# A change to a kernel

A Trainium2 kernel in raw Bass. Each change is traced through the code before it is run; then its result is given, and at the end why.

## The inputs

From the reference program:

~~~python
D_MODEL = 1024
BATCH = 1
SEQ = 1024
DEPTH = 1
D_MIX = D_MODEL
M_HEADS = 4
M_DH = 96
M_W = M_HEADS * M_DH
M_CHUNK = 64
M_CONV = 4
A_HEADS = 6
A_KV = 2
A_DH = 64
A_W = A_HEADS * A_DH
A_KVW = A_KV * A_DH
WINDOW = 128
S_HEADS = 4
S_DH = 64
S_W = S_HEADS * S_DH
S_BLOCK = 128
EPS = 1e-6
SPLITS = (M_W, M_W, M_HEADS, M_HEADS, M_W,
          A_W, A_KVW, A_KVW, A_W,
          S_W, S_W, S_W, S_W)
N_IN = int(sum(SPLITS))
OFFSETS = tuple(int(o) for o in np.cumsum(SPLITS)[:-1])
DEPTH_2 = 2
N_EVEN = (DEPTH_2 + 1) // 2
N_ODD = DEPTH_2 // 2
NSA_HEADS = 8
HEAD_DIM = 64
KV_GROUPS = 2
HEADS_PER_GROUP = NSA_HEADS // KV_GROUPS
N_BRANCH = 3
CMP_BLOCK = 32
CMP_STRIDE = 16
CMP_HIDDEN = 128
SEL_BLOCK = 64
SEL_TOPK = 8
WINDOW_2 = 512
Q_BLOCK = 128
FORCE_BONUS = 1e4
NEG = -1e30
POOL_WIDTH = D_MODEL // 2
POOL_WINDOWS = (2, 4, 8, 16)
POOL_GROUPS = len(POOL_WINDOWS)
POOL_GROUP_DIM = POOL_WIDTH // POOL_GROUPS
NSA_WIDTH = NSA_HEADS * HEAD_DIM
CONV_WIDTH = 31
def setup_inputs(seed=0):
    out = dict(first_inputs(seed))
    for name, value in second_inputs(seed + 1).items():
        if name != "x":
            out[name + "_2"] = value
    return out
def setup_inputs(seed=0):
    import zlib
    import numpy as np
    out = dict(_drawn_inputs(seed))
    spreads = {}
    factors = {'g_post': 2.948,
     'm_conv_b': 6.396,
     'm_b_i': 64.0,
     'm_norm_g': 4.623,
     'm_skip': 7.615,
     'a_sinks': 43.937,
     'cmp_pos_k_2': 29.645,
     'conv_b_pw1_2': 6.078,
     'conv_b_dw_2': 3.332,
     'conv_ln_b_2': 6.388,
     'conv_b_pw2_2': 3.951,
     'cmp_pos_v_2': 3.131}
    for name, (base, spread) in spreads.items():
        noise = np.random.default_rng([zlib.crc32(name.encode()), seed]).standard_normal(out[name].shape)
        drawn = base * np.exp(spread * noise) if base else spread * noise
        out[name] = __import__('jax').numpy.asarray(drawn.astype(out[name].dtype))
    for name, factor in factors.items():
        out[name] = (out[name] * factor).astype(out[name].dtype)
    return out
~~~

## The kernel

This version passes the check below. Parts that the changes do not touch are left out, as marked.

~~~python
import concourse.bass as bass
from concourse import mybir
from contextlib import ExitStack
F32 = mybir.dt.float32
F32R = mybir.dt.float32r
ALU = mybir.AluOpType
ACT = mybir.ActivationFunctionType
AX = mybir.AxisListType
P = 128
S = 1024
D = 1024
KC = D // P
TB = S // P
EPS = 1e-6
LN_EPS = 1e-5
NEG = -1e30
BIGF = 3e38
M_H, M_D, M_CONV = 4, 96, 4
M_W = M_H * M_D
A_H, A_D, A_W, A_KVW = 6, 64, 384, 128
S_H, S_D, S_W = 4, 64, 256
C_MU, C_MVG, C_MZ = 0, M_W, 2 * M_W + 2 * M_H
C_AQ = C_MZ + M_W
C_AK = C_AQ + A_W
C_AZ = C_AK + 2 * A_KVW
C_SQ = C_AZ + A_W
C_SK, C_SV, C_SZ = C_SQ + S_W, C_SQ + 2 * S_W, C_SQ + 3 * S_W
VGW = M_W + 2 * M_H
N_H, N_G, N_D = 8, 2, 64
N_CMP = 63
FF = 2816
FC = FF // P
CONV_W = 31
GC = 256
G_N = FF // GC
G_T = 3 * G_N
SLOT = KC * VGW
(V_C, V_BMOD, V_GPRE, V_GPOST, V_MIX, V_FFN, V_BPW1, V_BDW, V_LNG, V_LNB, V_BPW2) = (
    0, 8, 32, 40, 48, 64, 80, 96, 104, 112, 120)
V_WDW, V_FINAL = 128, 376
V_CW, V_CB, V_NG, V_SKIP, V_PS = 384, 400, 404, 408, 412
V_POS = 416
N_COLS = 448
# ... lines 44 to 47 left out
def build(nc, x, c, w_mod, b_mod, g_pre, g_post, w_in, m_conv_w, m_conv_b, m_wq, m_wk, m_b_i, m_b_f,
# ... lines 49 to 53 left out
    with ExitStack() as ctx:
        def sb(name, shape):
            return ctx.enter_context(nc.sbuf_tensor(name, shape, F32))
        def sem(name):
            return ctx.enter_context(nc.semaphore(name))
        xt = sb("xt", [P, KC, S])
        ring = sb("ring", [P, 2, SLOT])
        sc = sb("sc", [P, 4, S])
        cols = sb("cols", [P, N_COLS])
        ident = sb("ident", [P, P])
        ones = sb("ones", [P, P])
        with ExitStack() as other:
            ht = other.enter_context(nc.sbuf_tensor("ht", [P, KC, S], F32))
            big = other.enter_context(nc.sbuf_tensor("big", [P, FC * S], F32))
            dists = other.enter_context(nc.sbuf_tensor("dists", [P, S + 640], F32))
            tri = other.enter_context(nc.sbuf_tensor("tri", [P, P], F32))
        h_part = [ctx.enter_context(nc.sbuf_tensor("h_" + part_, [P, KC, S], F32R)) for part_ in ("high", "low")]
        w_part = [ctx.enter_context(nc.sbuf_tensor("w_" + part_, [P, 2, KC * GC], F32R)) for part_ in ("high", "low")]
        act_part = [ctx.enter_context(nc.sbuf_tensor("act_" + part_, [P, 2, 2, S], F32R)) for part_ in ("high", "low")]
        PASSES = ((0, 0), (1, 0), (0, 1))
# ... lines 74 to 78 left out
        ps = ctx.enter_context(nc.psum_tensor("ps", [P, 4096], F32))
        def bank(b, n=1):
            return ps[:, 512 * b:512 * (b + n)]
        def part(a, shape=None, parts=P):
            n = 1
            for s_ in shape:
                n *= s_
            v = big[0:parts, a:a + n]
            if len(shape) == 2:
                return v.rearrange("p (a b) -> p a b", a=shape[0])
            if len(shape) == 3:
                return v.rearrange("p (a b c) -> p a b c", a=shape[0], b=shape[1])
            return v
# ... lines 92 to 133 left out
        cdist = part(21060, (TB, N_CMP))
        force = part(21568, (TB, 16))
        imp = part(21696, (16 * 6,))
        psum_p = part(21792, (2, 68))
        w2s = misc[:, 64:192].rearrange("p (w d) -> p w d", w=2)
        pw_rc = part(22064, (16,))
        zp = part(0, (KC, S + CONV_W - 1))
        zc = part(8432, (KC, S))
        tap_diag = sc[:, :, :].rearrange("p a b -> p (a b)")[:, 0:CONV_W * P].rearrange("p (t n) -> p t n", t=CONV_W)
        sg = part(16624, (S,))
        ptmp = part(17648, (S,))
        s = Signals()
        s.w_used = sem("w_used")
        s.par_in = sem("par_in")
        s.x_in = sem("x_in")
        s.small_in = sem("small_in")
        s.const_ok = sem("const_ok")
# ... lines 151 to 165 left out
        s.w_split = sem("w_split")
        s.act_hi = sem("act_hi")
        s.act_ready = sem("act_ready")
        s.pad_ok = sem("pad_ok")
        s.diag_ok = sem("diag_ok")
        s.conv_out = sem("conv_out")
        s.zc_ok_pe = sem("zc_ok_pe")
        s.zc_ok = sem("zc_ok")
        s.zc_ok_pool = sem("zc_ok_pool")
        s.g_out = sem("g_out")
        s.dve_chain = sem("dve_chain")
        s.act_chain = sem("act_chain")
        s.pool_chain = sem("pool_chain")
        s.gate_out = sem("gate_out")
        s.gate_free = sem("gate_free")
        s.up_out = sem("up_out")
        s.up_free = sem("up_free")
# ... lines 183 to 235 left out
        T_IN = len(tiles)
        tiles += [6, 2, 1, 1, 2, 1, 1, 1, 1]
        T_QK = len(tiles)
        tiles += [2]
        T_OUT = len(tiles)
        tiles += [2] * 4
        T_NIN = len(tiles)
        NIN_TILES = "kv_c w1 q q w1 k v u u".split()
        tiles += [{"kv_c": 1, "w1": 1, "q": 4, "k": 2, "v": 2, "u": 1}[kind] for kind in NIN_TILES]
        T_POOL = len(tiles)
        tiles += [1]
        T_MIX = len(tiles)
        tiles += [1] * 4
        T_F = []
# ... lines 250 to 256 left out
        def freed(t):
            split_before = sum(max(0, min(G_T, t - 1 - t0)) for t0 in T_F)
            if any(t0 <= t - 2 < t0 + G_T for t0 in T_F):
                return s.w_split, split_before
            return s.w_used, t - 1 - split_before
        def slot(t, parts=P):
            return ring[0:parts, t % 2, :]
        def tile_of(t, k, n):
            return slot(t)[:, 0:k * n].rearrange("p (k n) -> p k n", k=k)
        win_v = w_in[0].rearrange("(k p) n -> p k n", p=P)
        nin_v = nsa_w_in_2[0].rearrange("(k p) n -> p k n", p=P)
        STAGES = ("loaded attention_in attended mlstm_in mlstm_rows mlstm_qk mlstm_scanned mlstm_out "
                  "y_1 x_1 mixer_in mixer_attended mixer_turned x_2 x_3 convolved conv_normed x_4 x_5").split()
        def stage(eng, name):
            eng.drain().then_inc(s.stage_end, 1)
            eng.wait_ge(s.stage_end, 4 * (STAGES.index(name) + 1))
        J_IN = 0
        J_IN2 = J_IN + 3 + 3 + 3 + 2 + 4 + 2
        J_OUT = J_IN2 + 4 + 4 + 4
        J_NIN = J_OUT + 8
        J_MIX = J_NIN + 2 + 4 + 2 + 4 + 4
        J_PW2 = J_MIX + 8
        def a_slope(h):
            return 2.0 ** (-8.0 * (h + 1) / A_H)
        def n_slope(h):
            return 2.0 ** (-(h + 1))
        def unit(kind, i, h, q, k, w, v, dist=None, slope=1.0, gate=None, g=0, first=True, last=True):
            un = Unit()
            un.kind, un.i, un.h, un.q, un.k, un.w, un.v = kind, i, h, q, k, w, v
            un.dist, un.slope, un.gate, un.g = dist, slope, gate, g
            un.block = ("swa", "stick").index(kind) * TB + i if kind in ("swa", "stick") else 2 * TB + i
            un.first, un.last = first, last
            return un
        def rows_of(half):
            return slice(64 * half, 64 * half + 64)
# ... lines 292 to 328 left out
        N_SWA = len(swa_units)
        N_FIRST = N_SWA + len(stick_units)
        LAG, LAG_STICK = 2, 3
        N_PAR = 21
        N_F, N_PW = (0, FC + KC), FC
        N_A = (0, FC)
        N_DOWN = (8, 8 + 8 * G_N)
        LAST = 1 + 3 * (G_N - 1) + 1
        POOL_CONV, PE_CONV = (0, 3), 5
        VECTOR_CONV = [n for n in range(KC) if n not in POOL_CONV and n != PE_CONV]
        H_MUL = {0: 0, 3: 8, 5: 16, 6: 24}
        H_OK = {0: 0, 2: 8, 3: 16, 4: 24, 5: 32, 6: 40, 7: 48}
        def weights_row(n):
            return (first_rows if n < N_FIRST else second_rows)[:, n % 4, :]
        def block_end(units, i):
            return i == len(units) - 1 or units[i + 1].i != units[i].i
# ... lines 345 to 347 left out
            def load(dst, src, arrived):
                sp.dma_start(dst, src).then_inc(arrived, 16)
# ... lines 350 to 352 left out
            def rows(v, n, w=P):
                return v.rearrange("(a b) -> a b", b=w)
# ... lines 355 to 384 left out
            def tile(t, *pairs):
                if t >= 2:
                    sp.wait_ge(*freed(t))
                for dst, src in pairs:
                    load(dst, src, w_ready[t % 2])
            def joined(t, src, pieces):
                w, at, pairs = tile_of(t, KC, sum(n for _, n in pieces)), 0, []
                for c0, n in pieces:
                    pairs.append((w[:, :, at:at + n], src[:, :, c0:c0 + n]))
                    at += n
                tile(t, *pairs)
# ... lines 396 to 482 left out
        def _(pe):
            mm = pe.matmul
            def need(t):
                pe.wait_ge(w_ready[t % 2], arrives[t])
            def group(j):
                if j >= 2:
                    pe.wait_ge(g_free[j % 2], j // 2)
                return bank(2 * (j % 2), 2)
            def feature_chunk(j, w, kk, src, m, norm=None):
                o = group(j)
                for half in range(2):
                    for k in range(kk):
                        if norm is not None and half == 0:
                            pe.wait_ge(s.h_ok, H_OK[norm] + k + 1)
                        last = mm(o[0:m, 512 * half:512 * half + 512], w(k), src(k)[:, 512 * half:512 * half + 512],
                                  start=k == 0, stop=k == kk - 1)
                last.then_inc(s.g_out, 1)
            def used():
                pe.drain().then_inc(s.w_used, 1)
# ... lines 502 to 515 left out
            def norm_sum(n):
                pe.wait_ge(s.sq_used, 8 * n + 8)
                for half in range(2):
                    last = mm(bank(6 + half), ones[:, :], sc[:, 2, 512 * half:512 * half + 512], start=True, stop=True)
                last.then_inc(s.sum_done, 1)
# ... lines 521 to 528 left out
            def wide(t, n, c0, m, count, norm=None):
                w = tile_of(t, KC, n)
                for i in range(count):
                    feature_chunk(j[0], lambda k: w[:, k, c0 + m * i:c0 + m * i + m], KC, hs, m,
                                  norm if i == 0 else None)
                    j[0] += 1
            def tokens(t, n, c0, m, per, stride):
                w = tile_of(t, KC, n)
                for i in range(TB // per):
                    o = group(j[0])
                    for b in range(per):
                        for k in range(KC):
                            last = mm(o[:, stride * b:stride * b + m], ht[:, k, P * (per * i + b):P * (per * i + b) + P],
                                      w[:, k, c0:c0 + m], start=k == 0, stop=k == KC - 1)
                    last.then_inc(s.g_out, 1)
                    j[0] += 1
# ... lines 545 to 551 left out
            def attention(units, n0, lag):
                N = len(units)
# ... lines 554 to 692 left out
            def compressed_tokens(kv):
                for g in range(2):
                    pe.wait_ge(s.cmp_hid, 2 * kv + g + 1)
                    if kv:
                        pe.wait_ge(s.cmp_copied, g + 1)
                    o = (3584, 3136)[g]
                    if kv == 0:
                        last = mm(ps[0:64, o:o + N_CMP], w2s[:, 0, :], hid[:, g, 0:N_CMP], start=True, stop=True)
                    else:
                        last = mm(ps[0:N_CMP, o:o + 64], hid[:, g, 0:N_CMP], w2s[:, 1, :], start=True, stop=True)
                    last.then_inc(s.cmp_h2, 1)
# ... lines 704 to 733 left out
            stage(pe, "mixer_turned")
            def product(t0, j0, norm=None, src=hs):
                for i in range(4):
                    t = t0 + i
                    need(t)
                    w = tile_of(t, KC, 256)
                    for m in range(2):
                        feature_chunk(j0 + 2 * i + m, lambda k: w[:, k, P * m:P * m + P], KC, src, P,
                                      norm if i + m == 0 else None)
                    used()
            def two_kinds(t, m, kind, n, ready, norm=None):
                o_sem, f_sem = ((s.gate_out, s.gate_free), (s.up_out, s.up_free))[kind]
                if m == 0:
                    pe.wait_ge(w_ready[t % 2], ready)
                pe.wait_ge(f_sem, n + 1)
                w = tile_of(t, KC, 256)
                for half in range(2):
                    for k in range(KC):
                        if norm is not None and half == 0:
                            pe.wait_ge(s.h_ok, H_OK[norm] + k + 1)
                        last = mm(bank(2 * kind + half), w[:, k, P * m:P * m + P],
                                  ht[:, k, 512 * half:512 * half + 512], start=k == 0, stop=k == KC - 1)
                last.then_inc(o_sem, 1)
                if m == 1:
                    used()
# ... lines 759 to 761 left out
            def split_mm(o, part_, w, rows, start, stop):
                return mm(o, w, rows, start=start and part_ == 0, stop=stop and part_ == 2)
            def gates_and_ups(l, i, group_, norm=None):
                q = 3 * group_ - 1 if group_ else 0
                n = N_F[l] + 2 * group_
                for kind in range(2):
# ... lines 768 to 770 left out
                    if group_:
                        for m in range(2):
                            pe.wait_ge((s.gate_free, s.up_free)[kind], i * 4 + (n + m))
                            pe.wait_ge(s.down_free, i * 16 + (N_DOWN[l] + 8 * (group_ - 2) + 4 + 2 * kind + m + 1))
                    order = [(k, m, half) for m in range(2) for half in range(2) for k in range(KC)]
# ... lines 776 to 785 left out
            def downs(l, i, group_, after):
# ... lines 787 to 791 left out
                for c_ in range(KC):
                    if after and c_ < 4:
                        pe.wait_ge((s.gate_free, s.up_free)[c_ // 2], i * 4 + (N_F[l] + 2 * group_ + 2 + c_ % 2 + 2))
                    else:
                        pe.wait_ge(s.down_free, i * 16 + (N_DOWN[l] + 8 * group_ + c_ - 3))
# ... lines 797 to 803 left out
            def ffn(l, norm):
                gates_and_ups(l, 0, 0, norm)
                with nc.tensor.Fori(0, (G_N - 1) // 2) as i:
                    for r in range(2):
                        gates_and_ups(l, i, 1 + r)
                        downs(l, i, r, True)
                downs(l, 0, G_N - 1, False)
            ffn(0, 3)
            norm_sum(4)
            stage(pe, "x_3")
            for i in range(4):
                for m in range(2):
                    for kind in range(2):
                        t = T_PW1 + 2 * i + kind
                        two_kinds(t, m, kind, N_PW + 2 * i + m, arrives[t], 4 if i + m + kind == 0 else None)
            pe.wait_ge(s.diag_ok, 1)
            pe.wait_ge(s.up_free, N_PW + PE_CONV + 2)
            for half in range(2):
                for t in range(CONV_W):
                    last = mm(bank(6 + half), tap_diag[:, t, :],
                              zp[:, PE_CONV, t + 512 * half:t + 512 * half + 512], start=t == 0, stop=t == CONV_W - 1)
            last.then_inc(s.conv_out, 1)
            for k in range(KC):
                if k in POOL_CONV:
                    pe.wait_ge(s.zc_ok_pool, POOL_CONV.index(k) + 1)
                elif k == PE_CONV:
                    pe.wait_ge(s.zc_ok_pe, 1)
                else:
                    pe.wait_ge(s.zc_ok, VECTOR_CONV.index(k) + 1)
                for half in range(2):
                    last = mm(bank(4 + half), ones[:, :], zc[:, k, 512 * half:512 * half + 512],
                              start=k == 0, stop=k == KC - 1)
            last.then_inc(s.mean_done, 1)
            stage(pe, "convolved")
            for k in range(KC):
                pe.wait_ge(s.sq_ready, 8 * 5 + k + 1)
                for half in range(2):
                    last = mm(bank(6 + half), ones[:, :], sc[:, k % 2, 512 * half:512 * half + 512],
                              start=k == 0, stop=k == KC - 1)
# ... lines 843 to 859 left out
        def _(a):
            f = a.activation
            chained = [0]
            def chain(ins):
                chained[0] += 1
                ins.then_inc(s.act_chain, 1)
                a.wait_ge(s.act_chain, chained[0])
            a.wait_ge(s.cols_ok, 1)
            f(misc[:, 8:16], cols[:, V_C:V_C + 8], ACT.Silu).then_inc(s.c_act, 1)
            def square(n, k, src):
                if 8 * n + k >= 2:
                    a.wait_ge(s.sq_used, 8 * n + k - 1)
                f(sc[:, k % 2, :], src[:, k, :], ACT.Square).then_inc(s.sq_ready, 1)
            def root(n, eps=EPS):
                if n == 5:
                    a.wait_ge(s.sq_used, 8 * n + 8)
                else:
                    a.wait_ge(s.sum_done, n + 1 - (n > 5))
                f(sc[:, 3, :], bank(6, 2), ACT.Sqrt, bias=eps, scale=1.0 / D).then_inc(s.rs_ready, 1)
            for k in range(KC):
                a.wait_ge(s.tr_free, k + 1)
# ... lines 881 to 885 left out
            for k in range(KC):
                a.wait_ge(s.h_mul, k + 1)
                f(ht[:, k, :], ht[:, k, :], ACT.Identity, bias=misc[:, 16 + k:17 + k]).then_inc(s.h_ok, 1)
            def copy_out(j, jobs):
                for outs, m, per, stride, pieces, funcs, scale in jobs:
# ... lines 891 to 914 left out
            def copy_pt(n, un):
                a.wait_ge(s.pt_done, n + 1)
                if n >= 2:
                    a.wait_ge(s.pv_done, n - 1)
                e = min(P, un.w)
                blocks = (un.w + P - 1) // P
                f(sc[0:e, 2 + n % 2, 0:P * blocks], ps[0:e, 2048:2048 + P * blocks], ACT.Copy).then_inc(s.pt_copied, 1)
            def soft_attention(units, n0):
                N = len(units)
# ... lines 924 to 934 left out
            def stick_attention(units, n0):
                N = len(units)
# ... lines 937 to 1008 left out
            def queries(j, i):
                a.wait_ge(s.g_out, j + 1)
                src = bank(2 * (j % 2), 2)
                f(nq[0:64, i, :], src[0:64, :], ACT.Copy, scale=N_D ** -0.5 / n_slope(i))
                f(nq[64:128, i, :], src[64:128, :], ACT.Copy, scale=N_D ** -0.5 / n_slope(i + 4)).then_inc(g_free[j % 2], 1)
            def hidden_values(kv):
                a.wait_ge(s.cmp_bias, kv + 1)
                if kv:
                    a.wait_ge(s.cmp_h2, 2)
                for g in range(2):
                    f(hid[:, g, 0:N_CMP], ps[:, 2048 + 512 * g:2048 + 512 * g + N_CMP], ACT.Gelu_apprx_tanh,
                      bias=hbias[:, kv:kv + 1]).then_inc(s.cmp_hid, 1)
            for kv, pairs in enumerate((pairs_k, pairs_v)):
                j = J_NIN + kv
# ... lines 1023 to 1041 left out
            for g in range(4):
                a.wait_ge(s.pool_mm, g + 1)
                f(ht[:, 4 + g, :], ps[:, 2048 + 1024 * (g % 2):3072 + 1024 * (g % 2)], ACT.Copy,
                  scale=cols[:, V_PS + g:V_PS + g + 1]).then_inc(s.pool_copied, 1)
            stage(a, "mixer_turned")
            def product_squares(n, j0):
                for k in range(KC):
                    j = j0 + k
                    a.wait_ge(g_free[j % 2], j // 2 + 1)
                    square(n, k, xt)
                root(n)
            product_squares(3, J_MIX)
            stage(a, "x_2")
            def gates(l, i, group_):
                for m in range(2):
                    n = N_F[l] + 2 * group_ + m
                    a.wait_ge(s.gate_out, i * 4 + (n + 1))
                    if group_:
                        a.wait_ge(s.act_ready, i * 4 + (N_A[l] + 2 * group_ + m - 1))
                    f(sc[:, m, :], bank(2 * m, 2), ACT.Silu).then_inc(s.gate_free, 1)
            def ffn(l, norm):
                for k in range(KC):
                    a.wait_ge(s.h_mul, H_MUL[norm] + k + 1)
                    f(h_part[0][:, k, :], sc[:, k % 2, :], ACT.Copy).then_inc(s.h_hi, 1)
                gates(l, 0, 0)
                with nc.scalar.Fori(0, (G_N - 1) // 2) as i:
                    for r in range(2):
                        gates(l, i, 1 + r)
                for k in range(KC):
                    a.wait_ge(s.down_free, N_DOWN[l] + 8 * (G_N - 1) + k + 1)
                    square(norm + 1, k, xt)
                root(norm + 1)
            a.nop().then_inc(s.gate_free, 1)
            ffn(0, 3)
            stage(a, "x_3")
            for n in range(KC):
                a.wait_ge(s.gate_out, N_PW + n + 1)
                a.wait_ge(s.up_free, N_PW + n + 1)
                f(sg, bank(0, 2), ACT.Sigmoid, bias=cols[:, V_BPW1 + 8 + n:V_BPW1 + 9 + n]).then_inc(s.gate_free, 1)
                if n == 0:
                    a.wait_ge(s.h_ok, H_OK[4] + 8)
                    for t in range(CONV_W):
                        last = f(tap_diag[:, t, :], ident[:, :], ACT.Copy,
                                 scale=cols[:, V_WDW + 8 * t + PE_CONV:V_WDW + 8 * t + PE_CONV + 1])
                    last.then_inc(s.diag_ok, 1)
            a.wait_ge(s.conv_out, 1)
            f(zc[:, PE_CONV, :], bank(6, 2), ACT.Identity, bias=cols[:, V_BDW + PE_CONV:V_BDW + PE_CONV + 1])\
                .then_inc(s.zc_ok_pe, 1)
            a.wait_ge(s.mean_done, 1)
            f(sc[:, 2, :], bank(4, 2), ACT.Copy, scale=1.0 / D).then_inc(s.mean_copied, 1)
            stage(a, "convolved")
            for k in range(KC):
                a.wait_ge(s.xc_done, k + 1)
                square(5, k, zc)
            root(5, LN_EPS)
            for k in range(KC):
                a.wait_ge(s.h_mul, H_MUL[5] + k + 1)
                f(ht[:, k, :], zc[:, k, :], ACT.Silu, bias=cols[:, V_LNB + k:V_LNB + k + 1],
                  scale=cols[:, V_LNG + k:V_LNG + k + 1]).then_inc(s.h_ok, 1)
            stage(a, "conv_normed")
            product_squares(6, J_PW2)
# ... lines 1103 to 1105 left out
            for t in range(TB):
                a.wait_ge(s.ft_done, t + 1)
                if t >= 2:
                    a.wait_ge(out_done[t % 2], 16 * (t // 2))
                f(sc[:, t % 2, :], bank(2 * (t % 2), 2), ACT.Copy).then_inc(s.out_ready, 1)
        @block.vector
        def _(v):
            tt, ts, stt = v.tensor_tensor, v.tensor_scalar, v.scalar_tensor_tensor
            mul, add, sub, mx = ALU.mult, ALU.add, ALU.subtract, ALU.max
            chained = [0]
            def chain(ins):
                chained[0] += 1
                ins.then_inc(s.dve_chain, 1)
                v.wait_ge(s.dve_chain, chained[0])
            v.nop().then_inc(s.up_free, 1)
            for _ in range(KC):
                v.nop().then_inc(s.down_free, 1)
            def sum_square(n, k):
                v.wait_ge(s.sq_ready, 8 * n + k + 1)
                if k == 0:
                    v.tensor_copy(sc[:, 2, :], sc[:, 0, :]).then_inc(s.sq_used, 1)
                else:
                    v.wait_ge(s.sq_used, 8 * n + k)
                    tt(sc[:, 2, :], sc[:, 2, :], sc[:, k % 2, :], add).then_inc(s.sq_used, 1)
            def added_and_squared(n, put):
                for k in range(KC + 1):
                    if k < KC:
                        put(k)
                    if k >= 1:
                        sum_square(n, k - 1)
            v.wait_ge(s.tr_done, 1)
            v.tensor_copy(cols[:, :], ps[:, 0:N_COLS]).then_inc(s.cols_ok, 1)
            def turned(k):
                v.wait_ge(s.tr_done, k + 2)
                v.tensor_copy(xt[:, k, :], bank(2 + 2 * (k % 2), 2)).then_inc(s.tr_free, 1)
            added_and_squared(0, turned)
            v.wait_ge(s.cols_ok, 1)
            v.wait_ge(s.small_in, 80)
            v.wait_ge(s.c_act, 1)
            for k in range(KC):
                v.wait_ge(w_ready[k % 2], arrives[k])
                w = slot(k)[:, 0:3 * D]
                if k == 0:
                    ts(mod_sum, w, misc[:, 8:9], None, mul).then_inc(s.w_used, 1)
                else:
                    v.wait_ge(s.w_used, k)
                    stt(mod_sum, w, misc[:, 8 + k:9 + k], mod_sum, mul, add).then_inc(s.w_used, 1)
            v.tensor_scalar(misc[:, 56:62], misc[:, 2:8], -1.0, None, mul)
            v.wait_ge(s.mod_done, 1)
# ... lines 1155 to 1157 left out
            def root(n):
                v.wait_ge(s.rs_ready, n + 1)
                chain(v.reciprocal(sc[:, 3, :], sc[:, 3, :]))
            def scaled(src, g0, dst, gains=cols, made=s.h_ok):
                for k in range(KC):
                    stt(dst[:, k, :], src[:, k, :], gains[:, g0 + k:g0 + k + 1], sc[:, 3, :], mul, mul).then_inc(made, 1)
            root(0)
            stage(v, "loaded")
            scaled(xt, 40, ht, misc, s.h_mul)
            stage(v, "attention_in")
            def block_out(un, n):
                src = bank(6 + un.block % 2)
                t = slice(P * un.i, P * un.i + P)
                v.wait_ge(s.pv_done, n + 1)
                if un.kind == "sel":
                    ins = v.tensor_copy(no[:, :, t], src.rearrange("p (c t) -> p c t", c=4))
                else:
                    z = (az if un.kind == "swa" else sz)[:, :, t]
                    ins = tt(z, src[:, 0:P * z.shape[1]].rearrange("p (c t) -> p c t", t=P), z, mul)
                ins.then_inc(s.o_free, 1)
            def divided(n, un):
                r = stat[:, n % 16, :]
# ... lines 1180 to 1192 left out
                if un.gate is not None:
                    ts(row, row, r[:, 2:3], un.gate, mul, mul).then_inc(s.e_done, 1)
                else:
                    ts(row, row, r[:, 2:3], None, mul).then_inc(s.e_done, 1)
            def selection(un):
                pp = psum_p[:, un.g, :]
# ... lines 1199 to 1210 left out
            def soft_attention(units, n0):
                N = len(units)
# ... lines 1213 to 1231 left out
            def stick_attention(units, n0):
                N = len(units)
# ... lines 1234 to 1342 left out
            def first_added(k):
                chain(stt(ht[:, k, :], ht[:, k, :], misc[:, 48 + k:49 + k], sc[:, 3, :], mul, mul))
                tt(xt[:, k, :], xt[:, k, :], ht[:, k, :], add).then_inc(s.x_add, 1)
# ... lines 1346 to 1351 left out
            for kv in range(2):
                v.wait_ge(s.cmp_h1, kv + 1)
                v.tensor_copy(hbias[:, kv:kv + 1], ps[:, 3072:3073]).then_inc(s.cmp_bias, 1)
                for g in range(2):
# ... lines 1356 to 1359 left out
                    else:
                        ins = v.tensor_copy(vcmp[:, g, :], src[0:N_CMP, :])
                    ins.then_inc(s.cmp_copied, 1)
            v.memset(psum_p, 0.0)
            stage(v, "mixer_in")
            soft_attention(nsa_units, N_FIRST)
            stage(v, "mixer_attended")
            stage(v, "mixer_turned")
            def add_product(j0, bias, norm):
                def put(k):
                    j = j0 + k
                    v.wait_ge(s.g_out, j + 1)
                    src = bank(2 * (j % 2), 2)
                    if bias is None:
                        ins = tt(xt[:, k, :], src, xt[:, k, :], add)
                    else:
                        ins = stt(xt[:, k, :], src, cols[:, bias + k:bias + k + 1], xt[:, k, :], add, add)
                    ins.then_inc(g_free[j % 2], 1)
                added_and_squared(norm, put)
                root(norm)
            add_product(J_MIX, None, 3)
            stage(v, "x_2")
            def split_tile(l, i, q):
                t = T_F[l] + q
                v.wait_ge(w_ready[t % 2], i * 48 + arrives[t])
                raw = slot(t)[:, 0:KC * GC]
                v.tensor_copy(w_part[0][:, t % 2, :], raw).then_inc(s.w_hi, 1)
                v.wait_ge(s.w_hi, i * 6 + (G_T * l + q + 1))
                tt(w_part[1][:, t % 2, :], raw, w_part[0][:, t % 2, :].bitcast(F32), sub).then_inc(s.w_split, 1)
            def hidden(l, i, group_):
                for m in range(2):
                    n, c_ = N_F[l] + 2 * group_ + m, N_A[l] + 2 * group_ + m
                    v.wait_ge(s.up_out, i * 4 + (n + 1))
                    v.wait_ge(s.gate_free, i * 4 + (n + 2))
                    row = sc[:, 2 + m, :]
                    hi, lo = (act_part[p_][:, group_ % 2, m, :] for p_ in range(2))
                    tt(row, bank(4 + 2 * m, 2), sc[:, m, :], mul).then_inc(s.up_free, 1)
                    v.wait_ge(s.up_free, i * 4 + (n + 2))
                    v.tensor_copy(hi, row).then_inc(s.act_hi, 1)
                    v.wait_ge(s.act_hi, i * 4 + (c_ + 1))
                    tt(lo, row, hi.bitcast(F32), sub).then_inc(s.act_ready, 1)
            def add_down(l, i, group_, k):
                v.wait_ge(s.down_out, i * 16 + (N_DOWN[l] - 8 + 8 * group_ + k + 1))
                v.wait_ge(s.down_free, i * 16 + (N_DOWN[l] + 8 * (group_ - 1) + k + 1))
                tt(xt[:, k, :], bank(2 * (k % 4), 2), xt[:, k, :], add).then_inc(s.down_free, 1)
            def middle(l, i, group_, add_before=True):
                q = 3 * group_ - 1
                split_tile(l, i, q)
                if add_before:
                    for k in range(KC):
                        add_down(l, i, group_ - 2, k)
                split_tile(l, i, q + 1)
                v.wait_ge(s.gate_out, i * 4 + (N_F[l] + 2 * group_ + 2))
                split_tile(l, i, q + 2)
                hidden(l, i, group_)
            def ffn(l, norm, gain):
                t0 = T_F[l]
                split_tile(l, 0, 0)
                for k in range(KC + 1):
                    if k < KC:
                        if k >= 2:
                            v.wait_ge(s.h_ok, H_OK[norm] + k - 1)
                        stt(sc[:, k % 2, :], xt[:, k, :], cols[:, gain + k:gain + k + 1], sc[:, 3, :], mul, mul)\
                            .then_inc(s.h_mul, 1)
                    if k >= 1:
                        v.wait_ge(s.h_hi, 8 * l + k)
                        tt(h_part[1][:, k - 1, :], sc[:, (k - 1) % 2, :], h_part[0][:, k - 1, :].bitcast(F32), sub)\
                            .then_inc(s.h_ok, 1)
                split_tile(l, 0, 1)
                hidden(l, 0, 0)
                middle(l, 0, 1, add_before=False)
                middle(l, 0, 2)
                with nc.vector.Fori(0, (G_N - 3) // 2) as i:
                    for r in range(2):
                        middle(l, i, 3 + r)
                split_tile(l, 0, LAST)
                for k in range(KC):
                    add_down(l, 0, G_N - 2, k)
                added_and_squared(norm + 1, lambda k: add_down(l, 0, G_N - 1, k))
                root(norm + 1)
            ffn(0, 3, V_FFN)
            stage(v, "x_3")
            scaled(xt, V_MIX + 8, ht)
            taps = lambda t, n: cols[:, V_WDW + 8 * t + n:V_WDW + 8 * t + n + 1]
            v.wait_ge(s.pad_ok, 1)
            def gated(n):
                v.wait_ge(s.up_out, N_PW + n + 1)
                v.wait_ge(s.gate_free, N_PW + n + 2)
                stt(zp[:, n, CONV_W - 1:], bank(2, 2), cols[:, V_BPW1 + n:V_BPW1 + n + 1], sg, add, mul)\
                    .then_inc(s.up_free, 1)
            def convolve(n, t0, t1):
                if t0 == 0:
                    v.wait_ge(s.up_free, N_PW + n + 2)
                for t in range(t0, t1):
                    if t == 0:
                        ins = ts(zc[:, n, :], zp[:, n, 0:S], taps(0, n), cols[:, V_BDW + n:V_BDW + n + 1], mul, add)
                    else:
                        ins = stt(zc[:, n, :], zp[:, n, t:t + S], taps(t, n), zc[:, n, :], mul, add)
                    if t < CONV_W - 1:
                        chain(ins)
                    else:
                        ins.then_inc(s.zc_ok, 1)
            gated(0); gated(1)
            convolve(1, 0, 22); gated(2); convolve(1, 22, CONV_W)
            convolve(2, 0, 13); gated(3); convolve(2, 13, CONV_W)
            gated(4); convolve(4, 0, 21); gated(5); convolve(4, 21, CONV_W)
            gated(6); convolve(6, 0, 22); gated(7); convolve(6, 22, CONV_W)
            convolve(7, 0, CONV_W)
            stage(v, "convolved")
            v.wait_ge(s.mean_copied, 1)
            for k in range(KC):
                tt(zc[:, k, :], zc[:, k, :], sc[:, 2, :], sub).then_inc(s.xc_done, 1)
            root(5)
            for k in range(KC):
                tt(zc[:, k, :], zc[:, k, :], sc[:, 3, :], mul).then_inc(s.h_mul, 1)
            stage(v, "conv_normed")
            add_product(J_PW2, V_BPW2, 6)
# ... lines 1477 to 1481 left out
        def _(g):
            chained = [0]
            def chain(ins):
                chained[0] += 1
                ins.then_inc(s.pool_chain, 1)
                g.wait_ge(s.pool_chain, chained[0])
            def select(o, pattern, op, fill, base, mult):
                return g.affine_select(out=o, in_=o, pattern=pattern, compare_op=op, fill=fill, base=base,
                                       channel_multiplier=mult)
            g.memset(sc[:, 0, 384:512], 0.0).then_inc(s.const_ok, 1)
            g.memset(ones[:, :], 1.0)
            chain(g.memset(ident[:, :], 0.0))
            select(ident[:, :], [[-1, P]], ALU.not_equal, 1.0, 0, 1).then_inc(s.const_ok, 1)
            dist = ht[:, 0, 0:256]
            chain(g.iota(dist, [[-1, 256]], base=P, channel_multiplier=1, allow_small_or_imprecise_dtypes=True))
# ... lines 1497 to 1548 left out
            for gi_ in range(4):
# ... lines 1550 to 1560 left out
                chain(g.tensor_tensor(u[:, gi_, 16:16 + S], src[:, 16:16 + S], u[:, gi_, 16:16 + S], ALU.subtract))
            g.nop().then_inc(s.pool_d, 1)
            stage(g, "mixer_attended")
            stage(g, "mixer_turned")
            stage(g, "x_2")
            stage(g, "x_3")
            g.memset(zp[:, :, 0:CONV_W - 1], 0.0).then_inc(s.pad_ok, 1)
            g.wait_ge(s.pad_ok, 1)
            for n in POOL_CONV:
                g.wait_ge(s.up_free, N_PW + n + 2)
                taps = lambda t: cols[:, V_WDW + 8 * t + n:V_WDW + 8 * t + n + 1]
                chain(g.tensor_scalar(zc[:, n, :], zp[:, n, 0:S], taps(0), cols[:, V_BDW + n:V_BDW + n + 1],
                                      ALU.mult, ALU.add))
                for t in range(1, CONV_W):
                    chain(g.tensor_scalar(ptmp, zp[:, n, t:t + S], taps(t), 1.0, ALU.mult, ALU.mult))
                    chain(g.tensor_tensor(zc[:, n, :], zc[:, n, :], ptmp, ALU.add))
                g.nop().then_inc(s.zc_ok_pool, 1)
            stage(g, "convolved")
            for name in STAGES[STAGES.index("convolved") + 1:]:
                stage(g, name)
_INS = ["x", "c", "w_mod", "b_mod", "g_pre", "g_post", "w_in", "m_conv_w", "m_conv_b", "m_wq", "m_wk", "m_b_i", "m_b_f",
        "m_norm_g", "m_skip", "a_sinks", "w_out", "mix_norm_2", "ffn_norm_2", "nsa_w_in_2", "cmp_pos_k_2",
        "cmp_pos_v_2", "cmp_k_w1_2", "cmp_k_w2_2", "cmp_v_w1_2", "cmp_v_w2_2", "pool_w_2", "pool_scale_2",
        "mix_w_out_2", "conv_w_pw1_2", "conv_b_pw1_2", "conv_w_dw_2", "conv_b_dw_2", "conv_ln_g_2", "conv_ln_b_2",
        "conv_w_pw2_2", "conv_b_pw2_2", "ffn_w_gate_2", "ffn_w_up_2", "ffn_w_down_2", "final_norm_2"]
_OUTS = [((1, S, D), "float32")]
def kernel(**inputs):
# ... lines 1588 to 1593 left out
    for name in _INS:
        a = _np.ascontiguousarray(inputs[name])
        arrays[f"in_{name}_dram"] = a
        args.append(nc.dram_tensor(f"in_{name}_dram", a.shape, _mybir.dt.from_np(a.dtype), kind="ExternalInput").ap())
    for i, (shape, dtype) in enumerate(_OUTS):
        dt = _mybir.dt.from_np(_np.dtype(dtype))
        args.append(nc.dram_tensor(f"out_{i}_dram", shape, dt, kind="ExternalOutput").ap())
# ... lines 1601 to 1604 left out
~~~

## The check

Each version is built for the chip and then run in the instruction-level simulator with its race detector on. The run must end, and the outputs must be finite and agree with the reference within bounds. A version can fail by a data race, a semaphore race, a deadlock, NaN or inf, wrong values, a read of memory that it has not written, or a refusal by the build. The simulator fills memory that was never written with NaN and refuses most reads of bytes that still belong to an earlier tile.

## Change 1, to the kernel above

~~~diff
--- before.py
+++ after.py
@@ -31,6 +31,8 @@
 FF = 2816
 FC = FF // P
 CONV_W = 31
+HALF = (1024 + CONV_W - 1) // 2
+N_EVEN, N_ODD = 16, 15
 GC = 256
 G_N = FF // GC
 G_T = 3 * G_N
@@ -137,11 +139,16 @@
         psum_p = part(21792, (2, 68))
         w2s = misc[:, 64:192].rearrange("p (w d) -> p w d", w=2)
         pw_rc = part(22064, (16,))
-        zp = part(0, (KC, S + CONV_W - 1))
+        zp = part(0, (KC, 2, HALF))
         zc = part(8432, (KC, S))
-        tap_diag = sc[:, :, :].rearrange("p a b -> p (a b)")[:, 0:CONV_W * P].rearrange("p (t n) -> p t n", t=CONV_W)
+        sum_diag = sc[:, 0:2, :].rearrange("p a b -> p (a b)").rearrange("p (t n) -> p t n", t=N_EVEN)
+        even_diag = part(17648, (N_EVEN, P))
+        odd_diag = part(19696, (N_ODD, P))
         sg = part(16624, (S,))
-        ptmp = part(17648, (S,))
+        later = part(21616, (HALF - 1,))
+        last_later = sc[:, 2, 0:HALF - 1]
+        sum_taps = part(22144, (N_EVEN, KC))
+        both = part(17648, (512,))
         s = Signals()
         s.w_used = sem("w_used")
         s.par_in = sem("par_in")
@@ -169,9 +176,10 @@
         s.pad_ok = sem("pad_ok")
         s.diag_ok = sem("diag_ok")
         s.conv_out = sem("conv_out")
-        s.zc_ok_pe = sem("zc_ok_pe")
         s.zc_ok = sem("zc_ok")
-        s.zc_ok_pool = sem("zc_ok_pool")
+        s.taps_ok = sem("taps_ok")
+        s.parts_ok = sem("parts_ok")
+        s.both_ok = sem("both_ok")
         s.g_out = sem("g_out")
         s.dve_chain = sem("dve_chain")
         s.act_chain = sem("act_chain")
@@ -334,8 +342,7 @@
         N_A = (0, FC)
         N_DOWN = (8, 8 + 8 * G_N)
         LAST = 1 + 3 * (G_N - 1) + 1
-        POOL_CONV, PE_CONV = (0, 3), 5
-        VECTOR_CONV = [n for n in range(KC) if n not in POOL_CONV and n != PE_CONV]
+        PE_CONV = KC - 1
         H_MUL = {0: 0, 3: 8, 5: 16, 6: 24}
         H_OK = {0: 0, 2: 8, 3: 16, 4: 24, 5: 32, 6: 40, 7: 48}
         def weights_row(n):
@@ -816,23 +823,28 @@
                     for kind in range(2):
                         t = T_PW1 + 2 * i + kind
                         two_kinds(t, m, kind, N_PW + 2 * i + m, arrives[t], 4 if i + m + kind == 0 else None)
-            pe.wait_ge(s.diag_ok, 1)
-            pe.wait_ge(s.up_free, N_PW + PE_CONV + 2)
-            for half in range(2):
-                for t in range(CONV_W):
-                    last = mm(bank(6 + half), tap_diag[:, t, :],
-                              zp[:, PE_CONV, t + 512 * half:t + 512 * half + 512], start=t == 0, stop=t == CONV_W - 1)
-            last.then_inc(s.conv_out, 1)
-            for k in range(KC):
-                if k in POOL_CONV:
-                    pe.wait_ge(s.zc_ok_pool, POOL_CONV.index(k) + 1)
-                elif k == PE_CONV:
-                    pe.wait_ge(s.zc_ok_pe, 1)
-                else:
-                    pe.wait_ge(s.zc_ok, VECTOR_CONV.index(k) + 1)
+            def mean_sum(k):
+                pe.wait_ge(s.zc_ok, k + 1)
                 for half in range(2):
                     last = mm(bank(4 + half), ones[:, :], zc[:, k, 512 * half:512 * half + 512],
                               start=k == 0, stop=k == KC - 1)
+                return last
+            for k in range(5):
+                mean_sum(k)
+            pe.wait_ge(s.diag_ok, 1)
+            pe.wait_ge(s.parts_ok, 1)
+            even, odd = zp[:, PE_CONV, 0, :], zp[:, PE_CONV, 1, :]
+            for t in range(N_EVEN):
+                last = mm(bank(6), sum_diag[:, t, :], odd[:, t:t + 512], start=t == 0, stop=t == N_EVEN - 1)
+            last.then_inc(s.conv_out, 1)
+            for t in range(N_EVEN):
+                mm(bank(7), even_diag[:, t, :], even[:, t:t + 512], start=t == 0, stop=t == N_EVEN - 1)
+            pe.wait_ge(s.gate_free, N_PW + PE_CONV + 2)
+            for t in range(N_ODD):
+                last = mm(bank(0), odd_diag[:, t, :], last_later[:, t:t + 512], start=t == 0, stop=t == N_ODD - 1)
+            last.then_inc(s.conv_out, 1)
+            for k in range(5, KC):
+                last = mean_sum(k)
             last.then_inc(s.mean_done, 1)
             stage(pe, "convolved")
             for k in range(KC):
@@ -1080,13 +1092,15 @@
                 f(sg, bank(0, 2), ACT.Sigmoid, bias=cols[:, V_BPW1 + 8 + n:V_BPW1 + 9 + n]).then_inc(s.gate_free, 1)
                 if n == 0:
                     a.wait_ge(s.h_ok, H_OK[4] + 8)
+                    a.wait_ge(s.taps_ok, 1)
+                    for t in range(N_EVEN):
+                        f(sum_diag[:, t, :], ident[:, :], ACT.Copy, scale=sum_taps[:, t, PE_CONV:PE_CONV + 1])
                     for t in range(CONV_W):
-                        last = f(tap_diag[:, t, :], ident[:, :], ACT.Copy,
+                        last = f((even_diag, odd_diag)[t % 2][:, t // 2, :], ident[:, :], ACT.Copy,
                                  scale=cols[:, V_WDW + 8 * t + PE_CONV:V_WDW + 8 * t + PE_CONV + 1])
                     last.then_inc(s.diag_ok, 1)
-            a.wait_ge(s.conv_out, 1)
-            f(zc[:, PE_CONV, :], bank(6, 2), ACT.Identity, bias=cols[:, V_BDW + PE_CONV:V_BDW + PE_CONV + 1])\
-                .then_inc(s.zc_ok_pe, 1)
+            a.wait_ge(s.conv_out, 2)
+            f(both, bank(6), ACT.Identity, bias=cols[:, V_BDW + PE_CONV:V_BDW + PE_CONV + 1]).then_inc(s.both_ok, 1)
             a.wait_ge(s.mean_done, 1)
             f(sc[:, 2, :], bank(4, 2), ACT.Copy, scale=1.0 / D).then_inc(s.mean_copied, 1)
             stage(a, "convolved")
@@ -1117,6 +1131,10 @@
                 chained[0] += 1
                 ins.then_inc(s.dve_chain, 1)
                 v.wait_ge(s.dve_chain, chained[0])
+            def paired(ins):
+                chained[0] += 1
+                ins.then_inc(s.dve_chain, 1)
+                v.wait_ge(s.dve_chain, chained[0] - 1)
             v.nop().then_inc(s.up_free, 1)
             for _ in range(KC):
                 v.nop().then_inc(s.down_free, 1)
@@ -1440,31 +1458,61 @@
             ffn(0, 3, V_FFN)
             stage(v, "x_3")
             scaled(xt, V_MIX + 8, ht)
-            taps = lambda t, n: cols[:, V_WDW + 8 * t + n:V_WDW + 8 * t + n + 1]
+            pair = cols[:, V_WDW:V_WDW + 16 * N_ODD].rearrange("p (m two n) -> p m two n", two=2, n=KC)
+            tt(sum_taps[:, 0:N_ODD, :], pair[:, :, 0, :], pair[:, :, 1, :], add)
+            v.tensor_copy(sum_taps[:, N_ODD, :], cols[:, V_WDW + 16 * N_ODD:V_WDW + 16 * N_ODD + KC]).then_inc(s.taps_ok, 1)
+            v.wait_ge(s.taps_ok, 1)
             v.wait_ge(s.pad_ok, 1)
+            tap = lambda t, n: cols[:, V_WDW + 8 * t + n:V_WDW + 8 * t + n + 1]
             def gated(n):
                 v.wait_ge(s.up_out, N_PW + n + 1)
                 v.wait_ge(s.gate_free, N_PW + n + 2)
-                stt(zp[:, n, CONV_W - 1:], bank(2, 2), cols[:, V_BPW1 + n:V_BPW1 + n + 1], sg, add, mul)\
-                    .then_inc(s.up_free, 1)
-            def convolve(n, t0, t1):
-                if t0 == 0:
-                    v.wait_ge(s.up_free, N_PW + n + 2)
-                for t in range(t0, t1):
+                halves = zp[:, n, :, HALF - 512:].rearrange("p two m -> p m two")
+                stt(halves, bank(2, 2).rearrange("p (m two) -> p m two", two=2), cols[:, V_BPW1 + n:V_BPW1 + n + 1],
+                    sg.rearrange("p (m two) -> p m two", two=2), add, mul).then_inc(s.up_free, 1)
+            def differences(n, rest):
+                even, odd = zp[:, n, 0, :], zp[:, n, 1, :]
+                v.wait_ge(s.up_free, N_PW + n + 2)
+                chain(tt(rest, even[:, 1:], odd[:, 0:HALF - 1], sub))
+                return tt(even, even, odd, sub)
+            def convolve(n, steps):
+                even, odd = zp[:, n, 0, :], zp[:, n, 1, :]
+                out = zc[:, n, :].rearrange("p (m two) -> p two m", two=2)
+                acc, other_ = sc[:, 3, 0:512], sc[:, 3, 512:1024]
+                for t in steps:
                     if t == 0:
-                        ins = ts(zc[:, n, :], zp[:, n, 0:S], taps(0, n), cols[:, V_BDW + n:V_BDW + n + 1], mul, add)
+                        chain(differences(n, later))
+                        chain(ts(acc, odd[:, 0:512], sum_taps[:, 0, n:n + 1], cols[:, V_BDW + n:V_BDW + n + 1], mul, add))
+                    elif t < N_EVEN:
+                        chain(stt(acc, odd[:, t:t + 512], sum_taps[:, t, n:n + 1], acc, mul, add))
+                    elif t == N_EVEN:
+                        chain(stt(other_, later[:, 0:512], tap(1, n), acc, mul, add))
+                        paired(stt(acc, even[:, 0:512], tap(0, n), acc, mul, add))
                     else:
-                        ins = stt(zc[:, n, :], zp[:, n, t:t + S], taps(t, n), zc[:, n, :], mul, add)
-                    if t < CONV_W - 1:
-                        chain(ins)
-                    else:
-                        ins.then_inc(s.zc_ok, 1)
-            gated(0); gated(1)
-            convolve(1, 0, 22); gated(2); convolve(1, 22, CONV_W)
-            convolve(2, 0, 13); gated(3); convolve(2, 13, CONV_W)
-            gated(4); convolve(4, 0, 21); gated(5); convolve(4, 21, CONV_W)
-            gated(6); convolve(6, 0, 22); gated(7); convolve(6, 22, CONV_W)
-            convolve(7, 0, CONV_W)
+                        m = t - N_EVEN
+                        if m < N_ODD:
+                            paired(stt(other_ if m < N_ODD - 1 else out[:, 1, :], later[:, m:m + 512], tap(2 * m + 1, n),
+                                       other_, mul, add))
+                        ins = stt(acc if m < N_EVEN - 1 else out[:, 0, :], even[:, m:m + 512], tap(2 * m, n), acc, mul, add)
+                        if m < N_EVEN - 1:
+                            paired(ins)
+                        else:
+                            ins.then_inc(s.zc_ok, 1)
+            STEPS = 2 * N_EVEN
+            gated(0)
+            convolve(0, range(0, 24)); gated(1); convolve(0, range(24, STEPS))
+            convolve(1, range(0, 20)); gated(2); convolve(1, range(20, STEPS))
+            convolve(2, range(0, 14)); gated(3); convolve(2, range(14, STEPS))
+            convolve(3, range(0, 12)); gated(4); convolve(3, range(12, STEPS))
+            convolve(4, range(0, 8)); gated(5); convolve(4, range(8, STEPS))
+            gated(6); convolve(5, range(0, 28)); gated(7)
+            differences(PE_CONV, last_later).then_inc(s.parts_ok, 1)
+            convolve(5, range(28, STEPS))
+            convolve(6, range(0, STEPS))
+            v.wait_ge(s.both_ok, 1)
+            out = zc[:, PE_CONV, :].rearrange("p (m two) -> p two m", two=2)
+            tt(out[:, 0, :], bank(7), both, add)
+            tt(out[:, 1, :], bank(0), both, add).then_inc(s.zc_ok, 1)
             stage(v, "convolved")
             v.wait_ge(s.mean_copied, 1)
             for k in range(KC):
@@ -1564,17 +1612,7 @@
             stage(g, "mixer_turned")
             stage(g, "x_2")
             stage(g, "x_3")
-            g.memset(zp[:, :, 0:CONV_W - 1], 0.0).then_inc(s.pad_ok, 1)
-            g.wait_ge(s.pad_ok, 1)
-            for n in POOL_CONV:
-                g.wait_ge(s.up_free, N_PW + n + 2)
-                taps = lambda t: cols[:, V_WDW + 8 * t + n:V_WDW + 8 * t + n + 1]
-                chain(g.tensor_scalar(zc[:, n, :], zp[:, n, 0:S], taps(0), cols[:, V_BDW + n:V_BDW + n + 1],
-                                      ALU.mult, ALU.add))
-                for t in range(1, CONV_W):
-                    chain(g.tensor_scalar(ptmp, zp[:, n, t:t + S], taps(t), 1.0, ALU.mult, ALU.mult))
-                    chain(g.tensor_tensor(zc[:, n, :], zc[:, n, :], ptmp, ALU.add))
-                g.nop().then_inc(s.zc_ok_pool, 1)
+            g.memset(zp[:, :, :, 0:HALF - 512], 0.0).then_inc(s.pad_ok, 1)
             stage(g, "convolved")
             for name in STAGES[STAGES.index("convolved") + 1:]:
                 stage(g, name)
~~~

### Trace

1. Hunks in order.
 - Constants: HALF = (1024+30)//2 = 527; N_EVEN, N_ODD = 16, 15.
 - Buffers: `zp` becomes (8, 2, 527). `sum_diag` sits in `sc` rows 0 and 1; `even_diag`, `odd_diag`, `later`, `sum_taps` and `both` in `big`; `last_later` in `sc` row 2. `ptmp` and `tap_diag` go.
 - Semaphores: `zc_ok_pe` and `zc_ok_pool` go; `taps_ok`, `parts_ok` and `both_ok` come. PE_CONV becomes 7.
 - PE: `mean_sum` into banks 4 and 5; the convolution of chunk 7 into banks 6, 7 and 0.
 - ACT: 16 sum diagonals, 31 tap diagonals, then `both` from bank 6.
 - Vector: `paired`, `sum_taps`, a `gated` that splits even and odd samples, `differences`, and a `convolve` of 32 steps with `acc` and `other_` in `sc` row 3.
 - Pool: only the pad memset stays.

2. Extents. `zp` is 8·2·527 = 8432 elements and ends where `zc` starts. `even_diag` is 17648..19696, `odd_diag` ..21616, `later` 21616..22142, `sum_taps` 22144..22272; `big` holds 22·1024 = 22528. `both` is 17648..18160, over the first four even diagonals. ACT writes it after `conv_out` reaches 2, when PE has finished reading them. `sum_diag` is 16·128 = 2048, exactly two rows of `sc`. No overlap is open here.

3. Is the split arithmetic right? Let E[m] = z[2m] and O[m] = z[2m+1]. The shared sum is Σ(w2j + w2j+1)·O[m+j], with w31 = 0. Adding Σ w2j·(E−O)[m+j] gives the even output; adding Σ w2j+1·(E[m+j+1] − O[m+j]) gives the odd one. The code does this: `later` is `even[:, 1:]` minus `odd[:, 0:HALF - 1]`. Its largest index is 14+511 = 525 of 526 elements; for `even` and `odd` it is 15+511 = 526 of 527. The pad is 15 per half, 30 samples in all, and `gated` writes 15..526. `pair` spans columns 128..368, and tap 30 comes from 368..376. The values agree.

4. Who writes `sum_taps` before ACT reads it? The `tt` writes rows 0..14; the copy writes row 15 and raises `taps_ok`. The Vector queue is strict FIFO on the Trainium skill's PSUM page, and ACT does `a.wait_ge(s.taps_ok, 1)`. Vector itself also waits for 1 before using them. Closed.

5. `sc` reuse. ACT writes `sum_diag` only after `h_ok` reaches H_OK[4]+8, so the squares and scaling are finished. `acc` overwrites the root in row 3 after `gated(0)`, whose `up_out` wait depends on all eight `h_ok` increments through PE. `last_later` is read by PE before `mean_done`, and ACT writes row 2 after that. Closed by those waits.

6. Can the counts hang? After ffn 0, `up_free` is 1+22 = 23; `gated(0)` makes it 24 = N_PW+0+2, `gated(7)` makes it 31. `gate_free` after n = 7 is 1+22+8 = 31 = N_PW+PE_CONV+2, so bank 0 is released for PE. `zc_ok` gets seven increments from chunks 0..6 and one from the final `tt`, which meets `mean_sum(7)`. `conv_out` gets 2. The final `tt` waits `both_ok`, ACT waits `conv_out` 2, PE waits `parts_ok` and `diag_ok`; none of these needs `mean_sum(5)` first. No cycle.

7. PSUM banks. The even matmuls write bank 7 and the odd ones bank 0 before `conv_out` 2. Vector reads banks 7 and 0 after `both_ok`, which follows ACT's read of bank 6. `mean_sum` uses only banks 4 and 5. Each final `tt` has one PSUM input and one SBUF input, legal for Vector. No collision is found.

8. Vector chain, start of a chunk. Steps 0..15 are under `chain`, so each accumulation waits for its predecessor. At t = 16 the `other_` op is chained (call it number c) and fully waited. The `acc` op is c+1 under `paired`, which waits only for c.

9. Middle trip, t = 17, m = 1. The odd op is c+2 and reads `other_`, whose writer c is finished. After it the wait is for c+1. The even op c+3 reads `acc`, whose writer c+1 is finished, then waits for c+2. So the lag of one is sound as long as the two streams alternate: the odd op's wait completes the previous `acc`.

10. Last trips. For t = 16+m the odd and even ops are c+2m and c+2m+1 (in chunk 5 one more each from m = 12 on, since `differences(PE_CONV, last_later)` has a `chain` of its own).
 - t = 30, m = 14: `m < N_ODD` is 14 < 15, so the odd op is c+28, writing `out[:, 1, :]`, with a wait for c+27. The even op is c+29, writing `acc`; `m < N_EVEN - 1` is 14 < 15, so `paired(ins)` waits for c+28 only.
 - t = 31, m = 15: 15 < 15 is false, so no odd op and none of its wait. `ins = stt(..., even[:, 15:527], tap(30, n), acc, mul, add)` follows immediately.
 The last wait covered c+28, and `acc` is written by c+29. Does anything else order them?

11. Search for a closing wait. The splits in `convolve` are at 24, 20, 14, 12, 8 and 28, none between 30 and 31, so no `gated` or other instruction stands between. `chain` is not used there, and no drain appears. The Trainium skill's VectorE page says the DRAIN between Vector ops does not make a same-engine read after write safe and that a semaphore or an intervening op removes the fault. FIFO issue therefore does not supply the completion needed. The 512-element `acc` is written by one instruction and read by the next, unordered, in every one of the seven chunks.

12. Is the lagged wait itself a semaphore race? All increments of `dve_chain` come from one in-order engine, so c+27 cannot be met by c+28 ahead of c+27. That stays closed. The fault is data order, not the count.

13. Remaining places. In `differences`, the in-place `even` update comes after the chained read of `even`; `later` is rewritten only after the odd op c+28 was waited for. The next chunk's `ts` to `acc` follows two chained ops, which finish behind the t = 31 reader in the same FIFO. For chunk 7 `parts_ok` sits on the last writer, with the first chained. ACT's diagonals end in `diag_ok`. These hold.

14. Weighing. Values, space, counts and banks trace clean. The unordered write and read of `acc` between steps 30 and 31 is certain on every schedule, first met in `convolve(0, range(24, STEPS))`. The forecast is that the race detector reports two unordered Vector accesses to `sc[:, 3, 0:512]`.

Verdict before the run: it fails with a data race (chance of passing: 5 in 100).

### Result

The version failed with a data race.

~~~text
RaceCondition: Single-core race (core 0)
READ(sc) without proper synchronization with prior op WRITE(sc) which is DVE instruction #1853, but this READ is only synchronized with DVE instructions through #1852.
Prior Instruction I-13377 : DVE TensorScalarPtr wait:S[dve_chain]>=606 out=[dt.float32@sc_set+3072:[[4096, 128], [1, 512]]] in=[dt.float32@big_set+14:[[22528, 128], [1, 512]], dt.float32@cols_set+352:[[448, 128], [1, 1]], dt.float32@sc_set+3072:[[4096, 128], [1, 512]]] op0=AluOpType.mult reverse0=False op1=AluOpType.add reverse1=False apply_transpose=False is_tensor_scalar_addr=False is_scalar_tensor_tensor=True is_tensor_tensor_scan=False negate_second_output=False  update:S[dve_chain]++1
Current Instruction I-13379 : DVE TensorScalarPtr wait:S[dve_chain]>=607 out=[dt.float32@big_set+8432:[[22528, 128], [2, 512]]] in=[dt.float32@big_set+15:[[22528, 128], [1, 512]], dt.float32@cols_set+368:[[448, 128], [1, 1]], dt.float32@sc_set+3072:[[4096, 128], [1, 512]]] op0=AluOpType.mult reverse0=False op1=AluOpType.add reverse1=False apply_transpose=False is_tensor_scalar_addr=False is_scalar_tensor_tensor=True is_tensor_tensor_scan=False negate_second_output=False  update:S[zc_ok]++1
~~~

## Trying a fix

Step 10 found this. I-13377 is the `m = 14` update of `acc` (`sc_set+3072`, tap column 352); I-13379 is the `m = 15` read of it (tap column 368), and its wait for 607 covers only DVE #1852, while the writer is #1853.

~~~diff
--- before.py
+++ after.py
@@ -1496,5 +1496,5 @@
                         ins = stt(acc if m < N_EVEN - 1 else out[:, 0, :], even[:, m:m + 512], tap(2 * m, n), acc, mul, add)
                         if m < N_EVEN - 1:
-                            paired(ins)
+                            (paired if m < N_ODD - 1 else chain)(ins)
                         else:
                             ins.then_inc(s.zc_ok, 1)
~~~

At m = 14 `chain` waits for the even update itself, so the m = 15 read of `acc` is ordered behind its writer. Both helpers raise `chained` by one, so no later count moves and no space is used. The next chunk overwrites `acc` only after two chained difference ops. The risk is a fault that the first one hid in chunk 7, its diagonals or the split arithmetic; those traced clean. Chance of passing: 88 in 100.

The patched version passed the check.

The run confirms that waiting for the m = 14 update of `acc` clears the race in all seven chunks, and that no second fault was hidden for this check; the patched version was not run on a chip. The patch cures the fault. It gives up no useful overlap, since the next Vector op reads `acc`, and keeps the whole change.

## Why change 1 failed

The rule is that some wait or an explicit drain before a read must cover the write it needs. A wait that lags one op behind leaves the latest write uncovered until another counted op and its wait have passed, or until another wait that covers that write or an explicit drain. The code gives the missing wait, and the Trainium skill's VectorE page says that the DRAIN does not supply it. Before the change, `chain(ins)` after every tap but the last protected the accumulation.

The page's measured stale cases are a scalar operand and a tile's tail. This read walks all 512 elements in the writer's order, so harm on a chip is unclear (not run).

The trace in hindsight. The forecast was right, and step 10 decided it: "The last wait covered c+28, and `acc` is written by c+29." Steps 8 and 9 set up that count, and step 11 ruled out a closing wait; steps 8 to 11 hold and rested on no left-out lines. The patched version settles, for this check, the closed doubts on counts, banks, extents and split arithmetic in steps 2 to 7, 12 and 13. It settles nothing about the chip.

To carry over. When interleaved chains on one engine share a wait that lags an op behind, run by hand the trips where the shorter chain ends: the lag is safe while the other chain's op and wait stand between an op and the next one that reads what it wrote or overwrites what it read or wrote, and where they do not, another wait or an explicit drain must cover the earlier op.
